# A change to a kernel

A Trainium2 kernel in raw Bass. Each change is traced through the code before it is run; then its result is given, and at the end why.

## The inputs

From the reference program:

~~~python
D_MODEL = 1024
BATCH = 1
SEQ = 512
DEPTH = 1
DEC_BATCH = 8
DEC_SEQ = 8
PAST_LEN = 256
PAGE_SIZE = 128
SSM_WIDTH = D_MODEL // 2
SSM_GROUP = 16
N_SSM_GROUPS = SSM_WIDTH // SSM_GROUP
SSM_STATE = 64
DT_MIN = 1e-3
DT_MAX = 1e-1
HEAD_DIM = 64
N_Q_HEADS = (D_MODEL // 2) // HEAD_DIM
N_KV_HEADS = 2
GQA = N_Q_HEADS // N_KV_HEADS
CMP_LEN = 32
CMP_STRIDE = 16
SLC_BLOCK = 64
TOP_N = 8
WINDOW = 512
Q_BLOCK = 128
NEG_INF = -1e30
FORCE_BONUS = 1e4
Q_W = N_Q_HEADS * HEAD_DIM
KV_W = 2 * N_KV_HEADS * HEAD_DIM
NSA_GATE_W = 3 * N_Q_HEADS
D_IN_PROJ = SSM_WIDTH + Q_W + 3 * KV_W + NSA_GATE_W + 2 * D_MODEL
N_EXPERT_GROUPS = 4
EXPERTS_PER_GROUP = 4
N_EXPERTS = N_EXPERT_GROUPS * EXPERTS_PER_GROUP
TOP_K_INNER = 2
D_FF_EXPERT = 256
MOE_CHUNK = 2048
PLE_DIM = 256
RMS_EPS = 1e-6
kernel_name = "hybrid_s5_nsa_hmoe_decode_step"
~~~

The reference program's inputs, by name, type and shape:

~~~text
x_prompt: float32 [1, 512, 1024]
x_sample: float32 [8, 8, 1024]
p_prompt: float32 [1, 1, 512, 256]
p_sample: float32 [1, 8, 8, 256]
cache_cmp_kv: float32 [1, 20, 128, 2, 2, 64]
cache_slc_kv: float32 [1, 20, 128, 2, 2, 64]
cache_win_kv: float32 [1, 8, 256, 2, 2, 64]
state_ssm: float32 [1, 8, 32, 64, 2]
page_table: int32 [8, 2]
norm1_g: float32 [1, 1024]
w_in: float32 [1, 1024, 3864]
ssm_lam_re: float32 [1, 32, 64]
ssm_lam_im: float32 [1, 32, 64]
ssm_log_dt: float32 [1, 32]
ssm_b_re: float32 [1, 32, 64, 16]
ssm_b_im: float32 [1, 32, 64, 16]
ssm_c_re: float32 [1, 32, 16, 64]
ssm_c_im: float32 [1, 32, 16, 64]
ssm_d: float32 [1, 512]
w_glu: float32 [1, 512, 512]
b_glu: float32 [1, 512]
cmp_pe: float32 [1, 2, 32, 64]
cmp_w1: float32 [1, 2, 32, 64, 64]
cmp_w2: float32 [1, 2, 64, 64]
w_ssm_out: float32 [1, 512, 1024]
w_nsa_out: float32 [1, 512, 1024]
w_o: float32 [1, 1024, 1024]
norm2_g: float32 [1, 1024]
w_route_group: float32 [1, 1024, 4]
b_route_group: float32 [1, 4]
w_route_expert: float32 [1, 1024, 16]
b_route_expert: float32 [1, 16]
w_exp_gate: float32 [1, 16, 1024, 256]
w_exp_up: float32 [1, 16, 1024, 256]
w_exp_down: float32 [1, 16, 256, 1024]
w_ple: float32 [1, 256, 1024]
w_ple_gate: float32 [1, 1024, 1024]
final_norm_g: float32 [1024]
~~~

## The kernel

This version passes the check below. Parts that the changes do not touch are left out, as marked.

~~~python
from contextlib import ExitStack
import math
import numpy as np
import concourse.bass as bass
from concourse import mybir
F32 = mybir.dt.float32
BF16 = mybir.dt.bfloat16
I32 = mybir.dt.int32
ALU = mybir.AluOpType
ACT = mybir.ActivationFunctionType
X = mybir.AxisListType.X
P = 128
D = 1024
KD = D // P
NP_, NSEQ, NDEC = 512, 8, 8
ROWS = NP_ + NSEQ * NDEC
HALF = ROWS // 2
TILES = [128, 128, 128, 128, 64]
NT = len(TILES)
PAST, PAGE = 256, 128
SSM_W, GRP, NG, NST = 512, 16, 32, 64
CH = 8
NCH = ROWS // CH
NPC = NP_ // CH
NS = NG // 2
HD, NH, NKV, GQA = 64, 8, 2, 4
KVW = 256
COL_Q, COL_KV, COL_GA, COL_GB = 512, 1024, 1816, 2840
NKVG = 3 * KVW + 3 * NH
SCALE = HD ** -0.5
NEG = -1e30
CL, CS = 32, 16
CT0 = CL
CTOK = CT0 + NP_ + NSEQ * PAST
NBLK = CTOK // CS - 1
CJ_P = CT0 // CS
CJ_S = CJ_P + NP_ // CS
SJ = PAST // CS
NE, FF = 16, 256
PLE = 256
CAP = 128
MAXR = -(-ROWS // CAP)
EPS = 1e-6
RING = 6
GELU = ACT.Gelu_apprx_tanh
class Plan:
    def __init__(self):
        self.at, self.by, self.count, self.order = {}, {}, {}, []
    def add(self, key, engine):
        self.at[key] = len(self.order)
        self.order.append(key)
        self.count[engine] = self.count.get(engine, 0) + 1
        self.by[key] = (engine, self.count[engine])
    def done(self, key):
        return self.at[key] + 1
def attention_items():
    items = []
    for b in range(4):
        items += [("c", b, 0, 0)]
        items += [("p", b, r, h) for r in (1, 2) for h in range(NH)]
    for t in range(NSEQ // 2):
        items += [("sc", t, 0, 0), ("s", t, 1, 0), ("s", t, 2, 0)]
    return items
ITEMS = attention_items()
GROUPS = []
# ... lines 66 to 70 left out
GROUP_OF = {i: g for g, m in enumerate(GROUPS) for i in m}
T_LAG, V_LAG, O_LAG = 2, 3, 2
def item_keys(it):
    kind, b = it[0], it[1]
    if kind == "p":
        return [128] * (b + 1)
    if kind == "c":
        return [128, 128]
    return [32] if kind == "sc" else [128, 128, 64]
def attention_steps():
    steps, late = [], []
    n = len(ITEMS)
    first = [it[0] for it in ITEMS].index("sc")
    for i in range(n + V_LAG + O_LAG):
        if 0 <= i - (first - 8) < 8:
            steps.append(("cached", i - (first - 8)))
        if i < n:
            steps.append(("score", i))
        if 0 <= i - T_LAG < n:
            steps.append(("turn", i - T_LAG))
        if 0 <= i - V_LAG < n:
            j = i - V_LAG
            steps.append(("value", j))
            if j == GROUPS[GROUP_OF[j]][-1]:
                steps.append(("gather", GROUP_OF[j]))
                if ITEMS[j][2] == 2:
                    late.append((i + O_LAG, GROUP_OF[j]))
        if late and late[0][0] == i:
            steps.append(("out", late.pop(0)[1]))
    return steps
KD_A = 3
def gate_jobs(p, m):
    for h in range(2):
        for w in ("ga", "gb"):
            p.add((w, m, h), "act")
def gates_out(buf, n):
    return len(range(buf, n, 4))
def make_plan():
# ... lines 109 to 114 left out
    for t in range(NT):
        for c in range(2):
            p.add(("kv", t, c), "act")
    p.add(("lam",), "dve")
    p.add(("c", 0), "dve")
# ... lines 120 to 135 left out
        gate_jobs(p, m)
    for i in range(8):
        p.add(("y", i), "dve")
    p.add(("fin",), "act")
    for t in range(CH):
        p.add(("zg", t), "dve")
    for m in range(4):
        for h in range(2):
            p.add(("glu", m, h), "act")
    p.add(("pe",), "act")
    for i in range(10):
        p.add(("ct", i), "act")
    for k in range(2):
        p.add(("pre", k), "dve")
    p.add(("kc",), "dve")
    p.add(("vcp",), "dve")
    p.add(("vcs",), "dve")
    for r in range(2):
        p.add(("ktp", r), "act")
    p.add(("ktn",), "act")
    for what, i in attention_steps():
        if what == "score":
            p.add(("s", i), "act")
        elif what == "turn":
            p.add(("t", i), "dve" if i % 2 else "act")
        elif what == "cached":
            p.add(("kts", i // 4, i % 4), "act")
        elif what == "out":
            p.add(("o", i), "dve")
    for m in range(KD):
        for h in range(2):
            for w in ("ab", "bb"):
# ... lines 168 to 185 left out
PLAN = make_plan()
WEIGHTS = [("u", ("u", NT - 1)), ("kv0", ("kv", NT - 1, 0)), ("kv1", ("kv", NT - 1, 1)), ("g0", ("gb", 1, 1)),
# ... lines 188 to 190 left out
NW = 3
W_AT = {name: i for i, (name, _) in enumerate(WEIGHTS)}
def build(nc, I, O):
    (y_prompt, y_sample, o_cmp_p, o_slc_p, o_win_p, o_ssm_p, o_cmp_s, o_slc_s, o_win_s, o_ssm_s) = O
    u_dram = nc.dram_tensor("u_rows", (ROWS, SSM_W), F32).ap()
    g_dram = nc.dram_tensor("gate_rows", (NSEQ * NDEC, 3 * NH), F32).ap()
    tg_dram = nc.dram_tensor("gates_by_features", (KD, P, 2, ROWS), F32).ap()
    k_dram = nc.dram_tensor("kernel_taps", (GRP, NG, P), F32).ap()
    h2_dram = nc.dram_tensor("h2_rows", (ROWS, D), F32).ap()
    list_dram = nc.dram_tensor("row_of_slot", (NE * MAXR * CAP, 1), I32).ap()
    ye_dram = nc.dram_tensor("expert_rows", (NE * CAP, D), F32).ap()
    w_in = I["w_in"][0]
    n_pool = I["cache_cmp_kv"].shape[1]
    PARS = 16 * 13
    with ExitStack() as ctx:
        def sem(name):
            return ctx.enter_context(nc.semaphore(name))
        def sb(name, shape, dt=F32, stack=ctx):
            return stack.enter_context(nc.sbuf_tensor(name, shape, dt))
        def flat(t):
            return (t if isinstance(t, bass.AP) else t[:]).rearrange("p a b -> p (a b)")
        ps = ctx.enter_context(nc.psum_tensor("ps", [P, 8, 512], F32))
        ident = sb("ident", [P, P])
        ident_b = sb("ident_b", [P, P], BF16)
        causal = sb("causal", [P, P], BF16)
# ... lines 216 to 230 left out
        kv = sb("kv", [P, NT, NKVG])
# ... lines 232 to 274 left out
        with ExitStack() as late:
            onsaT = sb("onsaT", [P, 4, ROWS], stack=late)
            with ExitStack() as at:
                w1_t = sb("w1", [P, 2 * CL * P], stack=at)
# ... lines 279 to 283 left out
                w2 = sb("w2", [P, 2, P], stack=at)
                pe_r = sb("pe_r", [2 * CL, 2, HD], stack=at)
                cxr = sb("cxr", [P, 4, 32], stack=at)
                rawc = flat(hT)[:, 0:NSEQ * 2 * KVW].rearrange("p (s u n) -> p s u n", s=NSEQ, u=2)
                cx = sb("cx", [P, 2, 2, NBLK], stack=at)
# ... lines 289 to 312 left out
            with ExitStack() as fin_s:
# ... lines 314 to 343 left out
                yg = wgu[:].rearrange("p u w k n -> p (u w k n)")[:, 0:4 * D].rearrange("p (u c n) -> p u c n", u=2, c=2)
                p_in = flat(kv)[:, 0:NT * PLE].rearrange("p (t n) -> p t n", t=NT)
                pT = flat(kv)[:, NT * PLE:NT * PLE + 2 * ROWS].rearrange("p (k n) -> p k n", k=2)
                gf = flat(kv)[:, NT * PLE + 2 * ROWS:NT * PLE + 2 * ROWS + D]
                tpg = flat(qT)[:, 0:1024].rearrange("p (u n) -> p u n", u=2)
        pe_done = sem("pe_done")
        drained = {"dve": sem("dve_drained"), "act": sem("act_drained")}
        dve_step, act_step, pool_step = sem("dve_step"), sem("act_step"), sem("pool_step")
        x_ld = [sem(f"x_loaded{t}") for t in range(NT)]
        w_ld = [sem(f"w_loaded{i}") for i in range(NW)]
        gains_ld, par_ld, rt_ld, gf_ld, p_ld = sem("gains_loaded"), sem("s5_params_loaded"), sem("router_loaded"), sem("final_gain_loaded"), sem("ple_rows_loaded")
        consts = sem("constants_made")
        sq_done, rstd_done = sem("sum_squares"), sem("rstd_made")
        u_out, uc_ld, k_out, w_toep = sem("u_written"), sem("u_by_chunks"), [sem(f"taps_written{u}") for u in range(2)], sem("toeplitz_loaded")
        dt_done, angles, trig = sem("dt_made"), sem("angles_made"), sem("sin_cos_made")
        powers, v_made, g_made = sem("powers_made"), sem("v_made"), sem("g_made")
        half_done = sem("first_kv_head_done")
        ucg_made = sem("u_by_groups")
        w_zero, ud_made, walked, y_gelu = sem("toeplitz_zeroed"), sem("skip_made"), sem("states_walked"), sem("y_activated")
        glu_made, fin_out, outs = sem("glu_made"), sem("states_written"), sem("outputs_written")
        gates_made, gd_out, gs_ld = sem("gates_made"), sem("gates_written"), sem("sample_gates_loaded")
        pt_ld = sem("page_table_loaded")
        w1_zero, w1_ld, pe_ld, raw_ld = sem("w1_zeroed"), sem("w1_loaded"), sem("embeddings_loaded"), [sem(f"raw_pages{i}") for i in range(NSEQ)]
        cache_ld = sem("caches_loaded")
        cmp_g = sem("cmp_gelu")
        masks, row_masks, qpad_made = sem("masks_made"), sem("row_masks_made"), sem("qpad_made")
        bglu_half, si_made = sem("glu_bias_halved"), sem("silu_made")
        s_max, s_prob, s_val, s_gath = sem("score_max"), sem("probabilities"), sem("values_done"), sem("values_taken")
        osd_made = sem("sample_outputs")
        merged_made = sem("merged_made")
        x_res, hn_made = sem("x_reloaded"), sem("hn_made")
        lg_made, lg_exp = sem("logit_diffs"), sem("logit_exps")
        gu_ld, wd_ld = ([sem(f"{w}_weights_loaded{u}") for u in range(2)] for w in ("gate_up", "down"))
        h2_out, list_zero, listed = [sem(f"h2_written{u}") for u in range(2)], sem("slots_zeroed"), sem("slots_filled")
        msk_made, pos_made, rounds_made = sem("choices_made"), sem("slots_made"), sem("rounds_made")
# ... lines 379 to 388 left out
        def bank(key):
            return ps[:, PLAN.at[key] % RING, :]
        def freed(key):
            last = PLAN.order[PLAN.at[key] - RING]
            return drained[PLAN.by[last][0]], PLAN.by[last][1]
        def emptied(key):
            return drained[PLAN.by[key][0]], PLAN.by[key][1]
# ... lines 396 to 400 left out
        def slot(name):
            return ring[W_AT[name] % NW]
        def wk(name, n, at=0, k=KD):
            return slot(name)[:, at:at + k * n].rearrange("p (k n) -> p k n", k=k)
        block = ctx.enter_context(nc.Block())
        @block.sync
        def _(sp):
            xp = I["x_prompt"][0].rearrange("(t p) d -> p t d", p=P)
            xs = I["x_sample"].rearrange("s q d -> (s q) d")
            def rows(src, t, dst):
                a = src[0][:, t, :] if t < 4 else src[1]
                return sp.dma_start(dst[0:TILES[t], t, :], a)
# ... lines 413 to 417 left out
                def one(src, at, n, k=KD):
                    sp.dma_start(slot(name)[:, at:at + k * n].rearrange("p (k n) -> p k n", k=k),
                                 src.rearrange("(k p) n -> p k n", p=P)).then_inc(s, 16)
# ... lines 421 to 459 left out
            load_weights("q")
            sp.wait_ge(*emptied(("kv", NT - 1, 1)))
            for n, (op, os) in enumerate(((o_cmp_p, o_cmp_s), (o_slc_p, o_slc_s), (o_win_p, None))):
                sp.dma_start(op[0, 0].rearrange("(t p) a h d -> p t (a h d)", p=P),
                             kv[:, 0:4, KVW * n:KVW * n + KVW]).then_inc(outs, 16)
                if os is not None:
                    sp.dma_start(os[0].rearrange("s q a h d -> (s q) (a h d)"),
                                 kv[0:64, 4, KVW * n:KVW * n + KVW]).then_inc(outs, 16)
            for s in range(NSEQ):
                sp.dma_start(o_win_s[0, s, PAST:PAST + NDEC].rearrange("q a h d -> q (a h d)"),
                             kv[NDEC * s:NDEC * s + NDEC, 4, 2 * KVW:3 * KVW]).then_inc(outs, 16)
            sp.dma_start(o_win_s[0, :, 0:PAST].rearrange("s p a h d -> s (p a h d)"),
                         I["cache_win_kv"][0].rearrange("s p a h d -> s (p a h d)")).then_inc(outs, 16)
            n_outs = 16 * (3 + 2 + NSEQ + 1)
            sp.wait_ge(u_out, 16 * NT)
            sp.wait_ge(v_made, 1)
# ... lines 476 to 498 left out
            def page(s, u):
                return sp.value_load(ptab[0:1, 2 * s + u:2 * s + u + 1], min_val=0, max_val=n_pool - 1)
            def load_raw(s):
                for u in range(2):
                    sp.dma_start(rawc[:, s, u, :],
                                 I["cache_cmp_kv"][0, bass.ds(page(s, u), 1)].rearrange("o p a h d -> (o p) (a h d)")
                                 ).then_inc(raw_ld[s], 16)
            sp.wait_ge(pe_done, PLAN.done(("gb", KD - 1, 1)))
            for s in range(NSEQ):
                load_raw(s)
            sp.wait_ge(*emptied(("fin",)))
            sp.dma_start(o_ssm_s[0].rearrange("q (s g) n r -> (q s) (g n r)", g=2),
                         fo.rearrange("p n r -> p (n r)")).then_inc(fin_out, 16)
            sp.dma_start(o_ssm_p[0, 0].rearrange("(s g) n r -> s (g n r)", g=2),
                         fo_p[:].rearrange("p n r -> p (n r)")).then_inc(fin_out, 16)
            sp.wait_ge(fin_out, 32)
            sp.wait_ge(glu_made, 8)
            for u in range(2):
                sp.dma_start(pe_r[:, u], I["cmp_pe"][0].rearrange("k i d -> (k i) d")).then_inc(pe_ld, 16)
            sp.wait_ge(w1_zero, 1)
            for h in range(NKV):
                for k in range(2):
                    sp.dma_start(w1[HD * h:HD * h + HD, k, :, HD * h:HD * h + HD],
                                 I["cmp_w1"][0][k].rearrange("i d e -> d i e")).then_inc(w1_ld, 16)
                sp.dma_start(w2[HD * h:HD * h + HD, :, HD * h:HD * h + HD],
                             I["cmp_w2"][0].rearrange("k d e -> d k e")).then_inc(w1_ld, 16)
            sp.wait_ge(pe_done, PLAN.done(("pre", 1)))
            sp.dma_start(caches[:, 1], I["cache_win_kv"][0].rearrange("s (h p) a b d -> p s h (a b d)", p=P)
                         ).then_inc(cache_ld, 16)
            for s in range(NSEQ):
                for u in range(2):
                    sp.dma_start(caches[:, 0, s, u, :],
# ... lines 531 to 535 left out
            def load_gates(m):
                sp.dma_start(gates[:, m % 4], tg_dram[m]).then_inc(tg_ld[m % 4], 16)
# ... lines 538 to 554 left out
            def load_gate_up(e, u):
                one = bass.ds(e, 1) if not isinstance(e, int) else slice(e, e + 1)
                sp.dma_start(wgu[:, u, :, :, :][:, 0], I["w_exp_gate"][0, one].rearrange("o (k p) n -> p (o k) n", p=P)).then_inc(gu_ld[u], 16)
                sp.dma_start(wgu[:, u, :, :, :][:, 1], I["w_exp_up"][0, one].rearrange("o (k p) n -> p (o k) n", p=P)).then_inc(gu_ld[u], 16)
            def load_down(e, u):
                one = bass.ds(e, 1) if not isinstance(e, int) else slice(e, e + 1)
                sp.dma_start(wdn[:, u], I["w_exp_down"][0, one].rearrange("o (k p) n -> p (o k) n", p=P)).then_inc(wd_ld[u], 16)
# ... lines 562 to 595 left out
        def _(pool):
            count = [0]
            def link(ins):
                count[0] += 1
                ins.then_inc(pool_step, 1)
                pool.wait_ge(pool_step, count[0])
            link(pool.memset(ident[:], 0.0))
            link(pool.affine_select(out=ident[:], in_=ident[:], compare_op=ALU.not_equal, fill=1.0, base=0,
                                    pattern=[[-1, P]], channel_multiplier=1))
            pool.tensor_copy(ident_b[:], ident[:]).then_inc(consts, 1)
            link(pool.memset(causal[:], 0.0))
            pool.affine_select(out=causal[:], in_=causal[:], compare_op=ALU.is_ge, fill=NEG, base=0,
# ... lines 608 to 617 left out
            def rstd(t, at):
                p = TILES[t]
                link(pool.tensor_scalar(stat[0:p, 1, t:t + 1], stat[0:p, 0, t:t + 1], 1.0 / D, EPS, ALU.mult, ALU.add))
                pool.tensor_tensor(stat[0:p, 2, t:t + 1], stat[0:p, 1, t:t + 1], halfneg[0:p], ALU.pow).then_inc(rstd_done, 1)
# ... lines 622 to 626 left out
            n9 = [P, NS, CH + 1, GRP]
            pr = pw[:, :, 0, :].rearrange("p t s -> p s t").unsqueeze(3).broadcast_to(n9)
            pi = pw[:, :, 1, :].rearrange("p t s -> p s t").unsqueeze(3).broadcast_to(n9)
            cr = cst[:, 0].unsqueeze(2).broadcast_to(n9)
            ci = cst[:, 1].unsqueeze(2).broadcast_to(n9)
            tg9 = tmp_g.rearrange("p (s t c) -> p s t c", s=NS, t=CH + 1)
            link(pool.tensor_tensor(gm[:, 0], pr, cr, ALU.mult))
            link(pool.tensor_tensor(tg9, pi, ci, ALU.mult))
            link(pool.tensor_tensor(gm[:, 0], gm[:, 0], tg9, ALU.subtract))
            link(pool.tensor_tensor(gm[:, 1], pi, cr, ALU.mult))
            link(pool.tensor_tensor(tg9, pr, ci, ALU.mult))
            link(pool.tensor_tensor(gm[:, 1], gm[:, 1], tg9, ALU.add))
            pool.tensor_scalar(gm[:, 1], gm[:, 1], -1.0, None, ALU.mult).then_inc(g_made, 1)
            pool.wait_ge(pe_done, PLAN.done(("vt", 7)))
            pool.memset(vn_t[:], 0.0).then_inc(w_zero, 1)
            pool.wait_ge(pe_done, PLAN.done(("x", 4)))
            pool.wait_ge(par_ld, PARS)
            pool.tensor_tensor(uc, uc, d_b[:].unsqueeze(1).broadcast_to([NCH, CH, SSM_W]), ALU.mult).then_inc(ud_made, 1)
            pool.wait_ge(fin_out, 32)
            pool.wait_ge(glu_made, 8)
            pool.memset(w2[:], 0.0)
            pool.memset(w1_t[:], 0.0).then_inc(w1_zero, 1)
            link(pool.memset(cm01[:], 1.0))
            link(pool.affine_select(out=cm01[:], in_=cm01[:], compare_op=ALU.is_ge, fill=0.0, base=-(CL - 1),
                                    pattern=[[P, 4], [-CS, 32]], channel_multiplier=1))
            pool.tensor_scalar(cmneg[:], cm01[:], -NEG, NEG, ALU.mult, ALU.add)
            link(pool.memset(sel4[:], 1.0))
            link(pool.affine_select(out=sel4[:], in_=sel4[:], compare_op=ALU.is_ge, fill=0.0, base=0,
                                    pattern=[[-32, 4]], channel_multiplier=1))
            link(pool.affine_select(out=sel4[:], in_=sel4[:], compare_op=ALU.is_ge, fill=0.0, base=31,
                                    pattern=[[32, 4]], channel_multiplier=-1))
            link(pool.iota(rowi[:, 0:1], [[0, 1]], base=0, channel_multiplier=1))
            link(pool.iota(csneg[:, 0, :], [[1, 32]], base=0, channel_multiplier=0, allow_small_or_imprecise_dtypes=True))
            pool.iota(nmk[:, 0], [[-16, 4], [1, 64]], base=0, channel_multiplier=0,
# ... lines 661 to 664 left out
            for k in range(NKV):
                for par in range(2):
                    dstq = qpad[HD * k:HD * k + HD].rearrange("p (s two) n -> p s two n", two=2)[:, :, par,
                                64 * par + 32 * k:64 * par + 32 * k + 32].rearrange("p s (g q) -> p s g q", g=GQA)
                    srcq = qT[HD * k:HD * k + HD, :, NP_:ROWS].rearrange("p g (s two q) -> p s two g q", two=2, q=NDEC)[:, :, par]
                    pool.tensor_copy(dstq, srcq).then_inc(qpad_made, 1)
            for t in range(NT):
# ... lines 672 to 683 left out
            def carry_waits(n):
                pool.wait_ge(pool_tick, n)
                pool.tensor_tensor(tick[:, 1:2], tick[:, 0:1], tick[:, 0:1], ALU.add).then_inc(pool_tick, 1)
# ... lines 687 to 716 left out
        def _(pe):
            def begin(key):
                if PLAN.at[key] >= RING:
                    pe.wait_ge(*freed(key))
                return bank(key)
            def finish(ins):
                ins.then_inc(pe_done, 1)
            def product(out, pairs):
                for n, (a, b) in enumerate(pairs):
                    ins = pe.matmul(out, a, b, start=(n == 0), stop=(n == len(pairs) - 1))
                return ins
# ... lines 728 to 742 left out
            for t in range(NT):
                p = TILES[t]
                for c in range(2):
                    o = begin(("kv", t, c))
                    pe.wait_ge(*w_need[f"kv{c}"])
                    finish(product(o[0:p, 0:396], [(hT[:, k, P * t:P * t + p], wk(f"kv{c}", 396)[:, k]) for k in range(KD)]))
            pe.wait_ge(par_ld, PARS)
# ... lines 750 to 762 left out
            def gate_products(m):
                w = wk(f"g{m // 2}", 2 * P, 0, 2 * KD)
                pe.wait_ge(*w_need[f"g{m // 2}"])
                for h in range(2):
                    for at, key in enumerate(("ga", "gb")):
                        o = begin((key, m, h))
                        finish(product(o[:, 0:HALF], [(w[:, KD * at + k, P * (m % 2):P * (m % 2) + P],
                                                       hT[:, k, HALF * h:HALF * h + HALF]) for k in range(KD)]))
# ... lines 771 to 822 left out
            for r in range(2):
                pe.transpose(o[:, P * r:P * r + P], fin[:, r, 1:1 + NSEQ], ident[:])
            for r in range(2):
                ins = pe.transpose(o[0:NS, 256 + P * r:256 + P * r + P], fin[:, r, 0], ident[:])
            finish(ins)
            pe.wait_ge(y_gelu, 8)
            for t in range(CH):
                o = begin(("zg", t))
                for b in range(4):
                    ins = pe.transpose(o[:, NCH * b:NCH * b + NCH], uc[:, t, P * b:P * b + P], ident[0:NCH, 0:NCH])
                finish(ins)
            pe.wait_ge(*emptied(("zg", CH - 1)))
# ... lines 835 to 840 left out
            o = begin(("pe",))
            pe.wait_ge(pe_ld, 32)
            finish(pe.transpose(o[:, 0:2 * CL], pe_r[:].rearrange("p u n -> p (u n)"), ident[0:64, 0:64]))
            for i in range(10):
                o = begin(("ct", i))
                if i >= 2:
                    pe.wait_ge(raw_ld[i - 2], 32)
                for u in range(2):
                    for k in range(2):
                        src = kv[:, 2 * i + u, P * k:P * k + P] if i < 2 else rawc[:, i - 2, u, P * k:P * k + P]
                        ins = pe.transpose(o[:, (2 * u + k) * P:(2 * u + k + 1) * P], src, ident[:])
                finish(ins)
            pe.wait_ge(*emptied(("ct", 9)))
            pe.wait_ge(w1_ld, 16 * 6)
            for k in range(2):
                o = begin(("pre", k))
                finish(product(o[:, 0:NBLK], [(w1[:, k, i], kvct[:, k, i:i + CS * (NBLK - 1) + 1:CS]) for i in range(CL)]))
            o = begin(("kc",))
            pe.wait_ge(cmp_g, 1)
            finish(pe.matmul(o[:, 0:NBLK], w2[:, 0], cx[:, 0, 1], start=True, stop=True))
            o = begin(("vcp",))
            pe.wait_ge(cmp_g, 3)
            finish(pe.matmul(o[:, 0:P], cxr[:].rearrange("p g j -> p (g j)"), w2[:, 1],
                             start=True, stop=True))
            o = begin(("vcs",))
            for t in range(4):
                j = CJ_S + 2 * SJ * t
                if t < 3:
                    ins = pe.matmul(o[0:32, P * t:P * t + P], cx[:, 1, 1, j:j + 32], w2[:, 1], start=True, stop=True)
                else:
                    ins = pe.matmul(o[0:31, P * t:P * t + P], cx[:, 1, 1, j:j + 31], w2[:, 1], start=True, stop=True)
            finish(ins)
            for r in range(2):
                o = begin(("ktp", r))
                for t in range(4):
                    ins = pe.transpose(o[:, P * t:P * t + P], kv[:, t, KVW * (r + 1):KVW * (r + 1) + P], ident[:])
                finish(ins)
            o = begin(("ktn",))
            for r in range(2):
                ins = pe.transpose(o[:, 64 * r:64 * r + 64], kv[0:64, 4, KVW * (r + 1):KVW * (r + 1) + P], ident[0:64, 0:64])
            finish(ins)
            pe.wait_ge(*emptied(("ktn",)))
            pe.wait_ge(consts, 2)
            pe.wait_ge(row_masks, 1)
            pe.wait_ge(qpad_made, 4)
            pe.wait_ge(*emptied(("vcs",)))
            for what, i in attention_steps():
                if what == "cached":
                    r, i = i // 4, i % 4
                    o = begin(("kts", r, i))
                    pe.wait_ge(cache_ld, 16 * 17)
                    for j in range(4):
                        ins = pe.transpose(o[:, P * j:P * j + P], caches[:, r, 2 * i + j // 2, j % 2, 0:P], ident[:])
                    finish(ins)
                    continue
                kind, b, r, h = ITEMS[i] if what in ("score", "turn", "value") else ITEMS[GROUPS[i][0]]
                kh, m = h // GQA, h % GQA
                lo = HD * kh
                if what == "score":
                    o = begin(("s", i))
                    if kind == "p":
                        n = P * (b + 1)
                        pe.matmul(o[:, 0:n], qT[lo:lo + HD, m, P * b:P * b + P], kt[lo:lo + HD, r - 1, 0:n], start=True, stop=False)
                        finish(pe.matmul(o[:, n - P:n], ident_b[:], causal[:], start=False, stop=True))
                    elif kind == "c":
                        for hh in range(NH):
                            if hh == GQA:
                                ins.then_inc(half_done, 1)
                                pe.wait_ge(half_done, b + 1)
                            l = HD * (hh // GQA)
                            ins = pe.matmul(o[:, 32 * hh:32 * hh + 32], qT[l:l + HD, hh % GQA, P * b:P * b + P],
                                            kc[l:l + HD, CJ_P:CJ_P + 32], start=True, stop=True)
                        finish(ins)
                    elif kind == "s":
# ... lines 915 to 923 left out
                elif what == "turn":
# ... lines 925 to 929 left out
                    for c, n in enumerate(item_keys(ITEMS[i])):
                        ins = pe.transpose(o[0:n, P * c:P * c + P], pb[:, i % 3, at:at + n], ident[:])
                        at += n
                    finish(ins)
# ... lines 934 to 1013 left out
            def turn_rows(j, n, u, half):
                pe.wait_ge(hg_ld[u], j * 128 + half * 16 + 16)
                pe.wait_ge(hgt_made, j * 32 + n * 2 + 2)
                for b in range(2):
                    for k in range(4):
                        ins = pe.transpose(ps[:, b, P * k:P * k + P], hg[:, u, (4 * b + k) * P:(4 * b + k + 1) * P], ident[:])
                    ins.then_inc(t_done, 1)
                pe.wait_ge(t_done, j * 32 + n * 2 + 2)
                pe.sem_inc(hg_free[u], 1)
            def gate_up(j, n, u, half):
                pe.wait_ge(gu_ld[u], j * 256 + half * 32 + 32)
                pe.wait_ge(hgt_made, j * 32 + n * 2 + 4)
                for w in range(2):
                    ins = product(ps[:, 2 + u, FF * w:FF * w + FF], [(hgT[:, u, k], wgu[:, u, w, k]) for k in range(KD)])
                ins.then_inc(g_done, 1)
            def turn_act(j, n, u):
                pe.wait_ge(act_made, j * 16 + n + 1)
                for f in range(2):
                    ins = pe.transpose(ps[:, 6 + u, P * f:P * f + P], si[:, u, P * f:P * f + P], ident[:])
                ins.then_inc(ta_done, 1)
            def down(j, n, u, half):
                pe.wait_ge(wd_ld[u], j * 128 + half * 16 + 16)
                pe.wait_ge(actt_made, j * 16 + n + 1)
                pe.wait_ge(d_taken, j * 32 + n * 2 + 2)
                for c in range(2):
                    ins = product(ps[:, 4 + c, :], [(actT[:, u, f], wdn[:, u, f, 512 * c:512 * c + 512]) for f in range(2)])
                    ins.then_inc(d_done, 1)
# ... lines 1041 to 1095 left out
        def turned_norm(dve, t, key, which, take, empty):
            p = TILES[t]
            for k in range(2):
                o = take(key + (k,))
                empty(dve.tensor_tensor(hT[:, 4 * k:4 * k + 4, P * t:P * t + p], o.rearrange("p (k n) -> p k n", k=4)[:, :, 0:p],
                                        g_cols[:, which, 4 * k:4 * k + 4].unsqueeze(2).broadcast_to([P, 4, p]), ALU.mult))
        def router_logits(dve, t, take, empty):
            p = TILES[t]
            o = take(("rt", t))
            empty(dve.tensor_tensor(lg[0:p, t], o[0:p, 0:20], b_rt[0:p], ALU.add))
        @block.scalar
        def _(act):
            def col(ap, n):
                return ap.rearrange("(k p) -> p k", p=P)
# ... lines 1110 to 1126 left out
            def take(key):
                act.wait_ge(pe_done, PLAN.done(key))
                return bank(key)
            def empty(ins):
                ins.then_inc(drained["act"], 1)
            def copy(key, dst, src):
                empty(act.activation(dst, src, ACT.Copy))
# ... lines 1134 to 1149 left out
            act.activation(sm[:, 2], ldt[:], ACT.Exp).then_inc(dt_done, 1)
            act.wait_ge(drained["act"], PLAN.by[("kv", NT - 1, 1)][1])
            for t in range(NT):
                p = TILES[t]
                act.activation(tgate[0:p, t], kv[0:p, t, 3 * KVW:], ACT.Tanh, scale=0.5).then_inc(gates_made, 1)
            act.wait_ge(angles, 1)
            act.activation(sm[:, 8], sm[:, 3], ACT.Exp)
            act.activation(sm[:, 9], sm[:, 6], ACT.Sin)
            act.activation(sm[:, 10], sm[:, 7], ACT.Sin).then_inc(trig, 1)
            def take_gates(m, stage):
                for h in range(2):
                    n = 2 * m + h
                    if gates_out(n % 4, n):
                        act.wait_ge(tg_out[n % 4], 16 * gates_out(n % 4, n))
                    for w, key in enumerate(("ga", "gb")):
                        o = take((key, m, h))
                        empty(act.activation(stage[:, n % 4, w], o[:, 0:HALF], ACT.Tanh, scale=0.5))
                    act.wait_ge(*emptied(("gb", m, h)))
                    act.dma_start(tg_dram[m][:, :, HALF * h:HALF * h + HALF], stage[:, n % 4]).then_inc(tg_out[n % 4], 16)
# ... lines 1169 to 1196 left out
            for i in range(8):
                act.wait_ge(*emptied(("y", i)))
                v = uc.rearrange("p t (b j g c) -> p t b g j c", b=4, j=4, g=2)[:, :, i // 2, i % 2]
                act.activation(v, v, GELU).then_inc(y_gelu, 1)
            o = take(("fin",))
            act.activation(fo.rearrange("p n r -> p r n"), o[:, 0:2 * P].rearrange("p (r n) -> p r n", r=2), ACT.Copy)
# ... lines 1203 to 1207 left out
                for h in range(2):
                    o = take(("glu", m, h))
                    empty(act.activation(gluT[:, m, HALF * h:HALF * h + HALF], o[:, 0:HALF], ACT.Tanh,
                                         bias=stat[:, 3, m:m + 1], scale=0.5))
            act.wait_ge(glu_made, 8)
            act.wait_ge(fin_out, 32)
            o = take(("pe",))
            copy(None, kvct[:, :, 0:CL], o[:, 0:2 * CL].rearrange("p (k i) -> p k i", k=2))
            for i in range(10):
                o = take(("ct", i))
                at = CT0 + 2 * P * i
                copy(None, kvct[:, :, at:at + 2 * P].rearrange("p k (u n) -> p u k n", u=2), o.rearrange("p (u k n) -> p u k n", u=2, k=2))
            for k in range(2):
                act.wait_ge(*emptied(("pre", k)))
                act.activation(cx[:, k, 1], cx[:, k, 0], GELU).then_inc(cmp_g, 1)
            act.activation(cxr[:], cx[:, 1, 0, CJ_P:CJ_P + 32].unsqueeze(1).broadcast_to([P, 4, 32]), GELU).then_inc(cmp_g, 1)
            for r in range(2):
                o = take(("ktp", r))
                copy(None, kt[:, r, 0:NP_], o)
            o = take(("ktn",))
            copy(None, kt[:, :, NP_:ROWS], o[:, 0:P].rearrange("p (r n) -> p r n", r=2))
            for what, i in attention_steps():
                if what == "score":
                    kind = ITEMS[i][0]
                    o = take(("s", i))
                    n = sum(item_keys(ITEMS[i]))
                    if i >= 3:
                        act.wait_ge(pe_done, PLAN.done(("t", i - 3)))
                    act.wait_ge(s_max, i + 1)
                    if kind == "c":
                        empty(act.activation(pb[:, i % 3, 0:n], sct[:, 0:n], ACT.Exp))
                    elif kind == "sc":
                        empty(act.activation(pb[:, i % 3, 0:n], sct[:, 0:n], ACT.Exp, bias=nm[:, i:i + 1], accum_out=rs[:, i:i + 1]))
                    else:
# ... lines 1242 to 1266 left out
            def tanh(j, n, u):
                act.wait_ge(g_done, j * 16 + n + 1)
                act.activation(th[:, u], ps[:, 2 + u, 0:FF], ACT.Tanh, scale=0.5).then_inc(th_made, 1)
            def take_act(j, n, u):
                act.wait_ge(ta_done, j * 16 + n + 1)
                act.activation(actT[:, u].rearrange("p f n -> p (f n)"), ps[:, 6 + u, 0:2 * P], ACT.Copy).then_inc(actt_made, 1)
            def take_down(j, n, u, half):
                act.wait_ge(ye_out[u], j * 128 + half * 16 + 16)
                for c in range(2):
                    act.wait_ge(d_done, j * 32 + n * 2 + (c + 1))
                    act.activation(ysb[:, u, 512 * c:512 * c + 512], ps[:, 4 + c, :], ACT.Copy).then_inc(d_taken, 1)
                act.wait_ge(d_taken, j * 32 + n * 2 + 4)
                act.dma_start(ye_dram[bass.ds(n * CAP, CAP), :], ysb[:, u]).then_inc(ye_out[u], 16)
# ... lines 1280 to 1310 left out
        def _(dve):
            count = [0]
            def link(ins):
                count[0] += 1
                ins.then_inc(dve_step, 1)
                dve.wait_ge(dve_step, count[0])
            def tt(out, a, b, op):
                return dve.tensor_tensor(out, a, b, op)
            def take(key):
                dve.wait_ge(pe_done, PLAN.done(key))
                return bank(key)
            def empty(ins):
                ins.then_inc(drained["dve"], 1)
# ... lines 1324 to 1433 left out
            with dve.Fori(0, NPC - 1) as c:
                now, nxt = bass.ds(c, 1), bass.ds(c + 1, 1)
                def h(r, at):
                    return (hst[:, r, :, at] if r is not None else hst[:, :, :, at])
                dve.tensor_tensor(walk[:, 2].unsqueeze(3), walk[:, 0].unsqueeze(3), hst[:, :, :, now], ALU.mult)
                dve.tensor_tensor(walk[:, 3, 0].unsqueeze(2), walk[:, 1, 0].unsqueeze(2), hst[:, 1, :, now], ALU.mult)
                dve.tensor_tensor(walk[:, 3, 1].unsqueeze(2), walk[:, 1, 1].unsqueeze(2), hst[:, 0, :, now], ALU.mult
                                   ).then_inc(dve_step, 1)
                dve.wait_ge(dve_step, c * 3 + (before + 1))
                dve.tensor_tensor(walk[:, 2], walk[:, 2], walk[:, 3], ALU.add).then_inc(dve_step, 1)
                dve.wait_ge(dve_step, c * 3 + (before + 2))
                dve.tensor_tensor(hst[:, :, :, nxt], hst[:, :, :, nxt], walk[:, 2].unsqueeze(3), ALU.add
                                   ).then_inc(dve_step, 1)
                dve.wait_ge(dve_step, c * 3 + (before + 3))
            count[0] = before + 3 * (NPC - 1)
            nine = [P, 1 + NSEQ, NS]
            hv = [hst[:, r, :, NPC - 1:NCH].rearrange("p s c -> p c s") for r in range(2)]
            a8 = [pw[:, CH, r].unsqueeze(1).broadcast_to(nine) for r in range(2)]
            t9 = [tmp9[:, j] for j in range(2)]
            for r, (p0, p1, op) in enumerate(((0, 1, ALU.subtract), (1, 0, ALU.add))):
# ... lines 1454 to 1464 left out
                o = take(("zg", t))
                empty(dve.tensor_copy(zgT.rearrange("p k (c t) -> p k c t", t=CH)[:, :, :, t],
                                      o[:, 0:4 * NCH].rearrange("p (k c) -> p k c", k=4)))
            dve.wait_ge(*emptied(("zg", CH - 1)))
            for m in range(4):
                for h in range(2):
                    cut = slice(HALF * h, HALF * h + HALF)
                    dve.wait_ge(*emptied(("glu", m, h)))
                    dve.scalar_tensor_tensor(gluT[:, m, cut], gluT[:, m, cut], 1.0, zgT[:, m, cut], ALU.add, ALU.mult
                                             ).then_inc(glu_made, 1)
            dve.wait_ge(glu_made, 8)
            dve.wait_ge(fin_out, 32)
            dve.wait_ge(masks, 1)
            link(dve.tensor_scalar(rowi[:, 1:2], rowi[:, 0:1], 7, None, ALU.bitwise_and))
            link(dve.tensor_scalar(rowi[:, 2:3], rowi[:, 0:1], 6, None, ALU.logical_shift_right))
            dve.tensor_copy(rowf[:, 0:1], rowi[:, 1:2])
            link(dve.tensor_copy(rowf[:, 1:2], rowi[:, 2:3]))
            dve.tensor_scalar(rowf[:, 2:3], rowf[:, 1:2], 8.0, None, ALU.mult)
            link(dve.tensor_scalar(rowf[:, 3:4], rowf[:, 1:2], 16.0, None, ALU.mult))
            link(dve.scalar_tensor_tensor(rowf[:, 0:1], rowf[:, 1:2], 8.0, rowf[:, 0:1], ALU.mult, ALU.add))
            dve.tensor_scalar(nmk[:, 1], nmk[:, 0], rowf[:, 2:3], NEG, ALU.is_lt, ALU.mult)
            link(dve.tensor_scalar(nmk[:, 2], nmk[:, 0], rowf[:, 0:1], NEG, ALU.is_gt, ALU.mult))
            tt(new_mask[:], nmk[:, 1], nmk[:, 2], ALU.add).then_inc(row_masks, 1)
            dve.tensor_scalar(csneg[:, 1], csneg[:, 0], rowf[:, 3:4], NEG, ALU.is_lt, ALU.mult)
            link(dve.tensor_scalar(csneg[:, 0], csneg[:, 0], rowf[:, 3:4], None, ALU.subtract))
            link(dve.tensor_scalar(csneg[:, 2], csneg[:, 0], float(SJ - 2), NEG, ALU.is_gt, ALU.mult))
            link(tt(csneg[:, 1], csneg[:, 1], csneg[:, 2], ALU.add))
            for k in range(2):
                o = take(("pre", k))
                link(dve.tensor_copy(cc[:, k:k + 1], o[:, 0:1]))
                empty(dve.tensor_scalar(cx[:, k, 0], o[:, 0:NBLK], cc[:, k:k + 1], None, ALU.add))
            o = take(("kc",))
            empty(dve.tensor_copy(kc[:], o[:, 0:NBLK]))
# ... lines 1498 to 1508 left out
            for what, i in attention_steps():
                if what == "score":
# ... lines 1511 to 1515 left out
                    elif kind == "c":
# ... lines 1517 to 1520 left out
                        link(dve.tensor_reduce(mx8[:], sv, axis=X, op=ALU.max))
                        tt(sv, sv, mx8[:].unsqueeze(2).broadcast_to([P, NH, 32]), ALU.subtract).then_inc(s_max, 1)
                        dve.wait_ge(*emptied(("s", i)))
                        link(dve.tensor_reduce(rs8[:], pv, axis=X, op=ALU.add))
# ... lines 1525 to 1626 left out
            def first_of_largest(sel, v, mx):
                link(dve.tensor_reduce(mx, v, axis=X, op=ALU.max))
                link(tt(sel, v, mx.unsqueeze(2).broadcast_to(q), ALU.is_equal))
                for j in range(4):
                    ins = dve.tensor_scalar(T5[:, :, j:j + 1], sel[:, :, j:j + 1], float(4 - j), None, ALU.mult)
                link(ins)
                link(dve.tensor_reduce(rtmp[:, 9, :, 0], T5, axis=X, op=ALU.max))
                link(tt(sel, T5, rtmp[:, 9, :, 0].unsqueeze(2).broadcast_to(q), ALU.is_equal))
# ... lines 1635 to 1648 left out
            tt(r16[:, :, 0:4], gl, mxg.unsqueeze(2).broadcast_to(q), ALU.subtract)
            tt(r16[:, :, 4:5], m2.unsqueeze(2), m1.unsqueeze(2), ALU.subtract).then_inc(lg_made, 1)
            n44 = [P, NT, 4, 4]
            for c, S in enumerate((S1, S2)):
# ... lines 1653 to 1690 left out
            def take_rows(j, n, u):
                for b in range(2):
                    dve.wait_ge(t_done, j * 32 + n * 2 + (b + 1))
                    ins = tt(hgT[:, u, 4 * b:4 * b + 4], ps[:, b].rearrange("p (k n) -> p k n", k=4),
                             g_cols[:, 1, 4 * b:4 * b + 4].unsqueeze(2).broadcast_to([P, 4, P]), ALU.mult)
                    ins.then_inc(hgt_made, 1)
            def activate(j, n, u):
                dve.wait_ge(th_made, j * 16 + n + 1)
                dve.scalar_tensor_tensor(th[:, u], th[:, u], 1.0, ps[:, 2 + u, 0:FF], ALU.add, ALU.mult).then_inc(si_made, 1)
                dve.wait_ge(si_made, j * 16 + n + 1)
                tt(si[:, u], th[:, u], ps[:, 2 + u, FF:2 * FF], ALU.mult).then_inc(act_made, 1)
            places = 4
            def place_link(j, ins, n):
                ins.then_inc(place_step, 1)
                dve.wait_ge(place_step, j * places + n)
# ... lines 1706 to 1748 left out
_INS = ["x_prompt", "x_sample", "p_prompt", "p_sample", "cache_cmp_kv", "cache_slc_kv", "cache_win_kv", "state_ssm",
# ... lines 1750 to 1753 left out
_OUTS = [(1, NP_, D), (NSEQ, NDEC, D), (1, 1, NP_, 2, NKV, HD), (1, 1, NP_, 2, NKV, HD), (1, 1, NP_, 2, NKV, HD),
         (1, 1, NG, NST, 2), (1, NSEQ, NDEC, 2, NKV, HD), (1, NSEQ, NDEC, 2, NKV, HD),
         (1, NSEQ, PAST + NDEC, 2, NKV, HD), (1, NSEQ, NG, NST, 2)]
def kernel(**inputs):
# ... lines 1758 to 1760 left out
    arrays, ins, outs = {}, {}, []
    for name in _INS:
        a = np.ascontiguousarray(inputs[name])
        arrays[f"in_{name}"] = a
        ins[name] = nc.dram_tensor(f"in_{name}", a.shape, mybir.dt.from_np(a.dtype), kind="ExternalInput").ap()
    for i, shape in enumerate(_OUTS):
        outs.append(nc.dram_tensor(f"out_{i}", shape, F32, kind="ExternalOutput").ap())
# ... lines 1768 to 1771 left out
~~~

## The check

Each version is built for the chip and then run in the instruction-level simulator with its race detector on. The run must end, and the outputs must be finite and agree with the reference within bounds. A version can fail by a data race, a semaphore race, a deadlock, NaN or inf, wrong values, a read of memory that it has not written, or a refusal by the build. The simulator fills memory that was never written with NaN and refuses most reads of bytes that still belong to an earlier tile.

## Change 1, to the kernel above

~~~diff
--- before.py
+++ after.py
@@ -145,14 +145,14 @@
     p.add(("pe",), "act")
     for i in range(10):
         p.add(("ct", i), "act")
+    for r in range(2):
+        p.add(("ktp", r), "act")
+    p.add(("ktn",), "act")
     for k in range(2):
         p.add(("pre", k), "dve")
     p.add(("kc",), "dve")
     p.add(("vcp",), "dve")
     p.add(("vcs",), "dve")
-    for r in range(2):
-        p.add(("ktp", r), "act")
-    p.add(("ktn",), "act")
     for what, i in attention_steps():
         if what == "score":
             p.add(("s", i), "act")
@@ -363,7 +363,7 @@
         glu_made, fin_out, outs = sem("glu_made"), sem("states_written"), sem("outputs_written")
         gates_made, gd_out, gs_ld = sem("gates_made"), sem("gates_written"), sem("sample_gates_loaded")
         pt_ld = sem("page_table_loaded")
-        w1_zero, w1_ld, pe_ld, raw_ld = sem("w1_zeroed"), sem("w1_loaded"), sem("embeddings_loaded"), [sem(f"raw_pages{i}") for i in range(NSEQ)]
+        w1_zero, w1_ld, pe_ld, raw_ld = [sem(f"w1_zeroed{u}") for u in range(2)], sem("w1_loaded"), sem("embeddings_loaded"), [sem(f"raw_pages{i}") for i in range(NSEQ)]
         cache_ld = sem("caches_loaded")
         cmp_g = sem("cmp_gelu")
         masks, row_masks, qpad_made = sem("masks_made"), sem("row_masks_made"), sem("qpad_made")
@@ -515,7 +515,6 @@
             sp.wait_ge(glu_made, 8)
             for u in range(2):
                 sp.dma_start(pe_r[:, u], I["cmp_pe"][0].rearrange("k i d -> (k i) d")).then_inc(pe_ld, 16)
-            sp.wait_ge(w1_zero, 1)
             for h in range(NKV):
                 for k in range(2):
                     sp.dma_start(w1[HD * h:HD * h + HD, k, :, HD * h:HD * h + HD],
@@ -644,8 +643,8 @@
             pool.tensor_tensor(uc, uc, d_b[:].unsqueeze(1).broadcast_to([NCH, CH, SSM_W]), ALU.mult).then_inc(ud_made, 1)
             pool.wait_ge(fin_out, 32)
             pool.wait_ge(glu_made, 8)
-            pool.memset(w2[:], 0.0)
-            pool.memset(w1_t[:], 0.0).then_inc(w1_zero, 1)
+            pool.memset(w1[HD:P, :, :, 0:HD], 0.0).then_inc(w1_zero[0], 1)
+            pool.wait_ge(w1_zero[0], 1)
             link(pool.memset(cm01[:], 1.0))
             link(pool.affine_select(out=cm01[:], in_=cm01[:], compare_op=ALU.is_ge, fill=0.0, base=-(CL - 1),
                                     pattern=[[P, 4], [-CS, 32]], channel_multiplier=1))
@@ -850,8 +849,19 @@
                         src = kv[:, 2 * i + u, P * k:P * k + P] if i < 2 else rawc[:, i - 2, u, P * k:P * k + P]
                         ins = pe.transpose(o[:, (2 * u + k) * P:(2 * u + k + 1) * P], src, ident[:])
                 finish(ins)
+            for r in range(2):
+                o = begin(("ktp", r))
+                for t in range(4):
+                    ins = pe.transpose(o[:, P * t:P * t + P], kv[:, t, KVW * (r + 1):KVW * (r + 1) + P], ident[:])
+                finish(ins)
+            o = begin(("ktn",))
+            for r in range(2):
+                ins = pe.transpose(o[:, 64 * r:64 * r + 64], kv[0:64, 4, KVW * (r + 1):KVW * (r + 1) + P], ident[0:64, 0:64])
+            finish(ins)
             pe.wait_ge(*emptied(("ct", 9)))
             pe.wait_ge(w1_ld, 16 * 6)
+            for u in range(2):
+                pe.wait_ge(w1_zero[u], 1)
             for k in range(2):
                 o = begin(("pre", k))
                 finish(product(o[:, 0:NBLK], [(w1[:, k, i], kvct[:, k, i:i + CS * (NBLK - 1) + 1:CS]) for i in range(CL)]))
@@ -869,15 +879,6 @@
                     ins = pe.matmul(o[0:32, P * t:P * t + P], cx[:, 1, 1, j:j + 32], w2[:, 1], start=True, stop=True)
                 else:
                     ins = pe.matmul(o[0:31, P * t:P * t + P], cx[:, 1, 1, j:j + 31], w2[:, 1], start=True, stop=True)
-            finish(ins)
-            for r in range(2):
-                o = begin(("ktp", r))
-                for t in range(4):
-                    ins = pe.transpose(o[:, P * t:P * t + P], kv[:, t, KVW * (r + 1):KVW * (r + 1) + P], ident[:])
-                finish(ins)
-            o = begin(("ktn",))
-            for r in range(2):
-                ins = pe.transpose(o[:, 64 * r:64 * r + 64], kv[0:64, 4, KVW * (r + 1):KVW * (r + 1) + P], ident[0:64, 0:64])
             finish(ins)
             pe.wait_ge(*emptied(("ktn",)))
             pe.wait_ge(consts, 2)
@@ -1217,15 +1218,15 @@
                 o = take(("ct", i))
                 at = CT0 + 2 * P * i
                 copy(None, kvct[:, :, at:at + 2 * P].rearrange("p k (u n) -> p u k n", u=2), o.rearrange("p (u k n) -> p u k n", u=2, k=2))
-            for k in range(2):
-                act.wait_ge(*emptied(("pre", k)))
-                act.activation(cx[:, k, 1], cx[:, k, 0], GELU).then_inc(cmp_g, 1)
-            act.activation(cxr[:], cx[:, 1, 0, CJ_P:CJ_P + 32].unsqueeze(1).broadcast_to([P, 4, 32]), GELU).then_inc(cmp_g, 1)
             for r in range(2):
                 o = take(("ktp", r))
                 copy(None, kt[:, r, 0:NP_], o)
             o = take(("ktn",))
             copy(None, kt[:, :, NP_:ROWS], o[:, 0:P].rearrange("p (r n) -> p r n", r=2))
+            for k in range(2):
+                act.wait_ge(*emptied(("pre", k)))
+                act.activation(cx[:, k, 1], cx[:, k, 0], GELU).then_inc(cmp_g, 1)
+            act.activation(cxr[:], cx[:, 1, 0, CJ_P:CJ_P + 32].unsqueeze(1).broadcast_to([P, 4, 32]), GELU).then_inc(cmp_g, 1)
             for what, i in attention_steps():
                 if what == "score":
                     kind = ITEMS[i][0]
@@ -1474,6 +1475,9 @@
                                              ).then_inc(glu_made, 1)
             dve.wait_ge(glu_made, 8)
             dve.wait_ge(fin_out, 32)
+            dve.memset(w2[0:HD, :, HD:P], 0.0)
+            dve.memset(w2[HD:P, :, 0:HD], 0.0)
+            dve.memset(w1[0:HD, :, :, HD:P], 0.0).then_inc(w1_zero[1], 1)
             dve.wait_ge(masks, 1)
             link(dve.tensor_scalar(rowi[:, 1:2], rowi[:, 0:1], 7, None, ALU.bitwise_and))
             link(dve.tensor_scalar(rowi[:, 2:3], rowi[:, 0:1], 6, None, ALU.logical_shift_right))
~~~

### Trace

1. The hunks, in order.
 - `make_plan`: `ktp` 0, `ktp` 1 and `ktn` move from after `vcs` to before `pre`.
 - `w1_zero` becomes two semaphores.
 - SP drops `sp.wait_ge(w1_zero, 1)` before the `w1`/`w2` loads.
 - Pool drops the full memsets of `w2` and `w1_t`; it zeroes `w1[HD:P, :, :, 0:HD]`, increments `w1_zero[0]` and waits on it.
 - PE moves the `ktp`/`ktn` transposes and adds two `w1_zero` waits.
 - ACT moves the `kt` copies ahead of the GELUs.
 - DVE gains two memsets on `w2` and one on `w1`, the last incrementing `w1_zero[1]`.

2. Ring positions, counted from `ct` 0 = 0: `ct` 9 = 9, `ktp` 0 = 10, `ktp` 1 = 11, `ktn` = 12, `pre` 0 = 13, `pre` 1 = 14, `kc` = 15, `vcp` = 16, `vcs` = 17, then the attention steps. PE now issues in this order, one `finish` each, so `PLAN.done` agrees with `pe_done`. On ACT, `take`/`copy` run `ct` 0..9, `ktp` 0, `ktp` 1, `ktn`; the GELUs increment `cmp_g`, not `drained`. DVE keeps `pre`, `kc`, `vcp`, `vcs`. Drain counts match the plan on both engines.

3. Can the new order deadlock or reuse a full bank? With RING = 6, `ktp` 0 waits for `ct` 4, `ktn` for `ct` 6, `pre` 0 for `ct` 7, `kc` for `ct` 9, `vcp` for `ktp` 0, `vcs` for `ktp` 1. ACT drains all of these before `act.wait_ge(*emptied(("pre", k)))`. `pre` needs nothing from the GELUs; `kc` needs `cmp_g` 1, which follows DVE's drain of `pre` 0; `vcp` needs 3. The first score waits for `ktn`, the next for `pre` 0. No cycle appears.

4. What did the late `ktn` wait carry? `pe.wait_ge(*emptied(("ktn",)))` formerly came after all three GELUs. Their results are read by `kc`, `vcp` and `vcs`, which still have `cmp_g` 1 and 3. `kc` itself is covered by `emptied(("vcs",))`, a later DVE drain. `kt` is covered by the `ktn` count, ACT being FIFO. That question ends there.

5. Every byte of `w1`: DMA fills partitions 0–63 columns 0–63 and partitions 64–127 columns 64–127, for k = 0, 1 and all 32 taps. Pool zeroes partitions 64–127 columns 0–63; DVE zeroes partitions 0–63 columns 64–127. The four blocks tile `w1` and are disjoint, so dropping SP's wait leaves no overlapping write. `w2` divides likewise between DMA and the two DVE memsets. No NaN survives in either weight.

6. Does PE see those zeros? Before `pre` 0 it waits for `w1_ld` at 96 (four `w1` DMAs plus two `w2`, 16 each), then both `w1_zero` at 1. The `w2` memsets carry no increment of their own, but they precede the incrementing memset on DVE. The Trainium skill's page on PSUM says VectorE queues are strict FIFO, while its VectorE page warns that a following DVE operation may read stale data. Here the reader is PE, behind a completion increment of a third operation 4096 elements long per partition; the skill's same page says an intervening operation removes the hazard. The printed code signals in the same pattern at `trig` and `lg_made`. Each semaphore is raised once, so no wait has two possible sources.

7. Is memory reused too early? SP, Pool and DVE all wait for `fin_out` 32 and `glu_made` 8 before touching `w1` or `w2`. SP lost its edge from Pool, but Pool's earlier `uc` product feeds the y results, GELU, `zg` and glu, so `glu_made` 8 lies after it. After `pre` 1, the `caches` load is behind PE, which has waited on both zeroings.

8. Could the earlier `kt` copy land on bytes still in use? It can now run before `pre` reads `kvct` and `w1`. The declarations of `kt` and `kvct` are left out, so no overlap can be shown or excluded. The source `kv` was drained by ACT long before, and `ct` already reads it.

9. Operand legality: the memsets start at partition 0 or 64, cover 64 partitions, have at most three free dimensions, and lie in SBUF. Pool touches no PSUM. DVE then waits for `masks`, which Pool raises without needing DVE.

10. Nothing printed leads to a fault. The riskiest new access is PE's read of the zeroed blocks; `pe.wait_ge(w1_zero[u], 1)` closes it. The residual doubt is the unseen placement of `kt`. The forecast is a pass.

Verdict before the run: it passes the check (chance of passing: 87 in 100).

### Result

The version passed the check.

## Why change 1 passed

A near version failed with a data race:

~~~text
RaceCondition: Serialization hazard (Pool instruction with Q7 core 0 writing SBUF partitions 64-79 then Pool instruction with Q7 core 4 writing SBUF partitions 64-79): the earlier instruction is Pool instruction #40 and engine Pool is only synchronized with Pool instructions through #37 when the current instruction issues; two Q7 cores both reading, or both writing, the same 16 SBUF partitions at the same time can corrupt data and hang the Pool engine (seen on trn2 hardware). Make the Pool engine wait for the earlier instruction's completion before it issues the current one.
Earlier instruction:
[cut]
~~~

From that version to this one:

~~~diff
--- before.py
+++ after.py
@@ -364,5 +364,5 @@
         gates_made, gd_out, gs_ld = sem("gates_made"), sem("gates_written"), sem("sample_gates_loaded")
         pt_ld = sem("page_table_loaded")
-        w1_zero, w1_ld, pe_ld, raw_ld = sem("w1_zeroed"), sem("w1_loaded"), sem("embeddings_loaded"), [sem(f"raw_pages{i}") for i in range(NSEQ)]
+        w1_zero, w1_ld, pe_ld, raw_ld = [sem(f"w1_zeroed{u}") for u in range(2)], sem("w1_loaded"), sem("embeddings_loaded"), [sem(f"raw_pages{i}") for i in range(NSEQ)]
         cache_ld = sem("caches_loaded")
         cmp_g = sem("cmp_gelu")
@@ -644,7 +644,6 @@
             pool.wait_ge(fin_out, 32)
             pool.wait_ge(glu_made, 8)
-            pool.memset(w2[0:HD, :, HD:P], 0.0)
-            pool.memset(w2[HD:P, :, 0:HD], 0.0)
-            pool.memset(w1[HD:P, :, :, 0:HD], 0.0).then_inc(w1_zero, 1)
+            pool.memset(w1[HD:P, :, :, 0:HD], 0.0).then_inc(w1_zero[0], 1)
+            pool.wait_ge(w1_zero[0], 1)
             link(pool.memset(cm01[:], 1.0))
             link(pool.affine_select(out=cm01[:], in_=cm01[:], compare_op=ALU.is_ge, fill=0.0, base=-(CL - 1),
@@ -862,5 +861,6 @@
             pe.wait_ge(*emptied(("ct", 9)))
             pe.wait_ge(w1_ld, 16 * 6)
-            pe.wait_ge(w1_zero, 2)
+            for u in range(2):
+                pe.wait_ge(w1_zero[u], 1)
             for k in range(2):
                 o = begin(("pre", k))
@@ -1476,5 +1476,7 @@
             dve.wait_ge(glu_made, 8)
             dve.wait_ge(fin_out, 32)
-            dve.memset(w1[0:HD, :, :, HD:P], 0.0).then_inc(w1_zero, 1)
+            dve.memset(w2[0:HD, :, HD:P], 0.0)
+            dve.memset(w2[HD:P, :, 0:HD], 0.0)
+            dve.memset(w1[0:HD, :, :, HD:P], 0.0).then_inc(w1_zero[1], 1)
             dve.wait_ge(masks, 1)
             link(dve.tensor_scalar(rowi[:, 1:2], rowi[:, 0:1], 7, None, ALU.bitwise_and))
~~~

The fragile place is Pool's new memset of `w1[HD:P, :, :, 0:HD]`. The cores of a Pool compute instruction are counted from the start partition of its operand, so this one, starting at 64, has core 0 write partitions 64-79. The next instruction, `link(pool.memset(cm01[:], 1.0))`, is a full-height memset that starts at 0, so core 4 writes 64-79. Two cores writing the same 16 partitions at once is the hazard the message states, and it calls it seen on trn2 hardware. `link` does not help here: it issues its instruction first and waits afterwards.

`pool.wait_ge(w1_zero[0], 1)`, placed between the two, keeps it right. The split semaphore makes that wait sound: only Pool raises `w1_zero[0]`, whereas the DVE memset raised the shared `w1_zero` in the near version.

The near version had three Pool memsets and no wait before `cm01`. Its message has core 0 then core 4 writing 64-79, with Pool synchronized only through #37. The message does not name the pair, but the three memsets without a wait match #38 to #40, which makes #40 the `w1` memset and the instruction after it the `cm01` memset.

The kernel before the change had no such mismatch here: `w2[:]`, `w1_t[:]` and `cm01[:]` all start at 0. Before the new memset, the earlier `uc` product (72 partitions from 0) is separated by `pool.wait_ge(glu_made, 8)`.

The trace in hindsight. The forecast was right, but the trace did not examine what decides the case: which Q7 cores write which partitions. Step 1 notes that Pool "waits on it", and step 6 that each semaphore is raised once; neither is tied to the Pool instruction that follows.

Step 10 is false: "The riskiest new access is PE's read of the zeroed blocks". It is Pool's start-64 memset followed by the start-0 `cm01` memset, closed by `pool.wait_ge(w1_zero[0], 1)`. Step 9 lists the start partitions 0 and 64 without drawing this consequence.

The ring positions, 96 and 4096 recount correctly. Step 7 (how `uc` reaches `glu_made`) and step 9 (who raises `masks`) rest on left-out lines. The pass settles step 8's overlap doubt for the simulator only.

To carry over. When a full-height Pool write is cut to one that starts at partition 64, recount the Q7 cores from the new start, and check that an unambiguous wait or an explicit drain makes its completion known to Pool before the next Pool instruction writes those partitions from start 0.
